# Convolution tap split across engines, router column sums in one PSUM bank, and earlier expert input transposes in the MoE loop

A Trainium2 kernel in Tile, reviewed for correctness before it was run.

## The reference

~~~python
import math
import jax, jax.numpy as jnp
from jax import lax
import numpy as np
D_MODEL = 1024
BATCH = 1
SEQ = 512
DEPTH = 2
N_A = DEPTH // 2
N_B = DEPTH - N_A
CONV_WIDTH = 31
N_HEADS = 8
HEAD_DIM = 64
V_DIM = 2 * HEAD_DIM
QK_WIDTH = 2 * N_HEADS * HEAD_DIM
V_WIDTH = N_HEADS * V_DIM
N_BUCKETS = 32
MAX_DISTANCE = 128
Q_BLOCK = 128
N_EXPERTS = 16
N_GROUPS = 4
EXPERTS_PER_GROUP = N_EXPERTS // N_GROUPS
TOP_K = 2
D_EXPERT = 512
ALPHA = (2.0 * DEPTH) ** 0.25
BETA = (8.0 * DEPTH) ** -0.25
LN_EPS = 1e-5
kernel_name = "yoco_conformer_diffattn_grouped_moe"
def layer_norm(x, g, b):
    xf = x.astype(jnp.float32)
    mu = jnp.mean(xf, -1, keepdims=True)
    var = jnp.mean(jnp.square(xf - mu), -1, keepdims=True)
    return ((xf - mu) * lax.rsqrt(var + LN_EPS) * g.astype(jnp.float32) + b.astype(jnp.float32)).astype(x.dtype)
def conformer_conv(x, w_pw1, b_pw1, w_dw, b_dw, g, b, w_pw2, b_pw2):
    h = x @ w_pw1 + b_pw1
    a, gate = jnp.split(h, 2, axis=-1)
    h = a * jax.nn.sigmoid(gate)
    h = lax.conv_general_dilated(
        h, w_dw[:, None, :].astype(h.dtype), window_strides=(1,),
        padding=[(CONV_WIDTH - 1, 0)],
        dimension_numbers=("NWC", "WIO", "NWC"),
        feature_group_count=D_MODEL) + b_dw
    h = jax.nn.silu(layer_norm(h, g, b))
    return h @ w_pw2 + b_pw2
def t5_bucket(n):
    n = jnp.maximum(n, 0)
    max_exact = N_BUCKETS // 2
    nf = jnp.maximum(n, 1).astype(jnp.float32)
    large = max_exact + (jnp.log(nf / max_exact) / math.log(MAX_DISTANCE / max_exact)
                         * (N_BUCKETS - max_exact)).astype(jnp.int32)
    large = jnp.minimum(large, N_BUCKETS - 1)
    return jnp.where(n < max_exact, n, large)
def diff_attention(x, k1, k2, v, w_q, lam_params, subln_g, w_o, rel_bias, layer_idx):
    bsz, seq, _ = x.shape
    n_blk = seq // Q_BLOCK
    lambda_init = 0.8 - 0.6 * math.exp(-0.3 * layer_idx)
    lp = lam_params.astype(jnp.float32)
    lam = jnp.exp(jnp.sum(lp[0] * lp[1])) - jnp.exp(jnp.sum(lp[2] * lp[3])) + lambda_init
    q = (x @ w_q).reshape(bsz, n_blk, Q_BLOCK, 2, N_HEADS, HEAD_DIM)
    q = jnp.transpose(q, (3, 1, 0, 4, 2, 5))
    scale = HEAD_DIM ** -0.5
    k_pos = jnp.arange(seq)
    def block(args):
        qb1, qb2, i = args
        q_pos = i * Q_BLOCK + jnp.arange(Q_BLOCK)
        rel = q_pos[:, None] - k_pos[None, :]
        bias = jnp.transpose(jnp.take(rel_bias, t5_bucket(rel), axis=0), (2, 0, 1)).astype(jnp.float32)
        causal = rel >= 0
        def probs(qb, k):
            s = jnp.einsum("bhqd,bhkd->bhqk", qb, k).astype(jnp.float32) * scale + bias
            return jax.nn.softmax(jnp.where(causal, s, -jnp.inf), axis=-1)
        a = probs(qb1, k1) - lam * probs(qb2, k2)
        return jnp.einsum("bhqk,bhkv->bhqv", a.astype(v.dtype), v)
    out = lax.map(block, (q[0], q[1], jnp.arange(n_blk)))
    out = jnp.transpose(out, (1, 0, 3, 2, 4)).reshape(bsz, seq, N_HEADS, V_DIM)
    of = out.astype(jnp.float32)
    of = of * lax.rsqrt(jnp.mean(jnp.square(of), -1, keepdims=True) + LN_EPS) * subln_g.astype(jnp.float32)
    of = of * (1.0 - lambda_init)
    return of.astype(x.dtype).reshape(bsz, seq, V_WIDTH) @ w_o
def grouped_moe(x, router_w, router_bias, w_gate, w_up, w_down):
    bsz, seq, d = x.shape
    x2 = x.reshape(-1, d)
    aff = jax.nn.sigmoid((x2 @ router_w).astype(jnp.float32))
    sel = (aff + router_bias.astype(jnp.float32)).reshape(-1, N_GROUPS, EXPERTS_PER_GROUP)
    grp_score = jnp.sum(lax.top_k(sel, 2)[0], -1)
    g_idx = jnp.argmax(grp_score, -1)
    in_grp = jnp.take_along_axis(sel, g_idx[:, None, None], axis=1)[:, 0]
    _, local = lax.top_k(in_grp, TOP_K)
    e_idx = g_idx[:, None] * EXPERTS_PER_GROUP + local
    w = jnp.take_along_axis(aff, e_idx, -1)
    w = w / jnp.sum(w, -1, keepdims=True)
    gates = jnp.sum(jax.nn.one_hot(e_idx, N_EXPERTS, dtype=jnp.float32) * w[..., None], axis=1)
    def step(acc, ew):
        g_e, wg_e, wu_e, wd_e = ew
        h = jax.nn.silu(x2 @ wg_e) * (x2 @ wu_e)
        return acc + (h @ wd_e) * g_e[:, None].astype(x2.dtype), None
    out, _ = lax.scan(step, jnp.zeros_like(x2), (gates.T, w_gate, w_up, w_down))
    return out.reshape(bsz, seq, d)
def setup_inputs(seed: int = 0) -> dict:
    key = jax.random.key(seed)
    ks = jax.random.split(key, 32)
    nrm = jax.random.normal
    D, f32 = D_MODEL, jnp.float32
    w_kv_k = nrm(ks[9], (D, QK_WIDTH), f32) * D ** -0.5
    w_kv_v = nrm(ks[10], (D, V_WIDTH), f32) * D ** -0.5 * BETA
    return {
        "x": nrm(ks[0], (BATCH, SEQ, D), f32),
        "a_w_pw1": nrm(ks[1], (N_A, D, 2 * D), f32) * D ** -0.5,
        "a_b_pw1": 0.02 * nrm(ks[2], (N_A, 2 * D), f32),
        "a_w_dw": nrm(ks[3], (N_A, CONV_WIDTH, D), f32) * CONV_WIDTH ** -0.5,
        "a_b_dw": 0.02 * nrm(ks[4], (N_A, D), f32),
        "a_ln_g": 1.0 + 0.02 * nrm(ks[5], (N_A, D), f32),
        "a_ln_b": 0.02 * nrm(ks[6], (N_A, D), f32),
        "a_w_pw2": nrm(ks[7], (N_A, D, D), f32) * D ** -0.5 * BETA,
        "a_b_pw2": 0.02 * nrm(ks[8], (N_A, D), f32),
        "w_kv": jnp.concatenate([w_kv_k, w_kv_v], axis=1),
        "b_w_q": nrm(ks[11], (N_B, D, QK_WIDTH), f32) * D ** -0.5,
        "b_lambda": 0.1 * nrm(ks[12], (N_B, 4, HEAD_DIM), f32),
        "b_subln_g": 1.0 + 0.02 * nrm(ks[13], (N_B, V_DIM), f32),
        "b_w_o": nrm(ks[14], (N_B, V_WIDTH, D), f32) * V_WIDTH ** -0.5 * BETA,
        "rel_bias": 0.5 * nrm(ks[15], (N_BUCKETS, N_HEADS), f32),
        "ln_mix_g": 1.0 + 0.02 * nrm(ks[16], (DEPTH, D), f32),
        "ln_mix_b": 0.02 * nrm(ks[17], (DEPTH, D), f32),
        "ln_ffn_g": 1.0 + 0.02 * nrm(ks[18], (DEPTH, D), f32),
        "ln_ffn_b": 0.02 * nrm(ks[19], (DEPTH, D), f32),
        "router_w": nrm(ks[20], (D, N_EXPERTS), f32) * D ** -0.5,
        "router_bias": 0.01 * nrm(ks[21], (N_EXPERTS,), f32),
        "moe_w_gate": nrm(ks[22], (DEPTH, N_EXPERTS, D, D_EXPERT), f32) * D ** -0.5,
        "moe_w_up": nrm(ks[23], (DEPTH, N_EXPERTS, D, D_EXPERT), f32) * D ** -0.5,
        "moe_w_down": nrm(ks[24], (DEPTH, N_EXPERTS, D_EXPERT, D), f32) * D_EXPERT ** -0.5 * BETA,
    }
def reference(x, a_w_pw1, a_b_pw1, a_w_dw, a_b_dw, a_ln_g, a_ln_b, a_w_pw2, a_b_pw2,
              w_kv, b_w_q, b_lambda, b_subln_g, b_w_o, rel_bias,
              ln_mix_g, ln_mix_b, ln_ffn_g, ln_ffn_b,
              router_w, router_bias, moe_w_gate, moe_w_up, moe_w_down):
    bsz, seq, _ = x.shape
    k1 = k2 = v = None
    for l in range(DEPTH):
        if l < N_A:
            mix = conformer_conv(x, a_w_pw1[l], a_b_pw1[l], a_w_dw[l], a_b_dw[l],
                                 a_ln_g[l], a_ln_b[l], a_w_pw2[l], a_b_pw2[l])
        else:
            if l == N_A:
                kv = x @ w_kv
                k = kv[..., :QK_WIDTH].reshape(bsz, seq, 2, N_HEADS, HEAD_DIM)
                k = jnp.transpose(k, (2, 0, 3, 1, 4))
                k1, k2 = k[0], k[1]
                v = jnp.transpose(kv[..., QK_WIDTH:].reshape(bsz, seq, N_HEADS, V_DIM), (0, 2, 1, 3))
            j = l - N_A
            mix = diff_attention(x, k1, k2, v, b_w_q[j], b_lambda[j], b_subln_g[j], b_w_o[j], rel_bias, l)
        x = layer_norm(ALPHA * x + mix, ln_mix_g[l], ln_mix_b[l])
        ffn = grouped_moe(x, router_w, router_bias, moe_w_gate[l], moe_w_up[l], moe_w_down[l])
        x = layer_norm(ALPHA * x + ffn, ln_ffn_g[l], ln_ffn_b[l])
    return x
_drawn_inputs = setup_inputs
def setup_inputs(seed=0):
    import zlib
    import numpy as np
    out = dict(_drawn_inputs(seed))
    spreads = {}
    factors = {'a_b_pw1': 3.638, 'b_subln_g': 4.482}
    for name, (base, spread) in spreads.items():
        noise = np.random.default_rng([zlib.crc32(name.encode()), seed]).standard_normal(out[name].shape)
        drawn = base * np.exp(spread * noise) if base else spread * noise
        out[name] = __import__('jax').numpy.asarray(drawn.astype(out[name].dtype))
    for name, factor in factors.items():
        out[name] = (out[name] * factor).astype(out[name].dtype)
    return out
~~~

## The kernel before

This version passed the check below.

Parts that the change does not touch are left out, as marked.

~~~python
import itertools
import math
from contextlib import ExitStack
import numpy as np
import concourse.bass as bass
import concourse.tile as tile
from concourse import mybir
from concourse._compat import with_exitstack
F32 = mybir.dt.float32
F32R = mybir.dt.float32r
F16 = mybir.dt.float16
I32 = mybir.dt.int32
AF = mybir.ActivationFunctionType
ALU = mybir.AluOpType
ET = mybir.EngineType
AX = mybir.AxisListType
PSUM = bass.MemoryType.PSUM
DRAM = bass.MemoryType.DRAM
P = 128
D = 1024
T = 512
NT = T // P
KC = D // P
TAPS = 31
HEADS = 8
E = 16
NG = 4
F = 512
EPS = 1e-5
ALPHA = 4.0 ** 0.25
LAM0 = 0.8 - 0.6 * math.exp(-0.3 * 1)
BIG = 1.0e30
MAX_EXTRA = 12
FIRST = ((0, 0), (1, 0), (0, 1), (2, 0), (1, 1), (0, 2), (2, 1), (1, 2), (2, 2))
RAW = 4
W_LOW = "VV" * 16
SEGS = {0: 'G31', 1: 'V31', 2: 'G31', 3: 'V31', 4: 'P31', 5: 'V31', 6: 'P24 V7', 7: 'V31'}
SEG_ORDER = (1, 4, 3, 0, 7, 5, 2, 6)
CV_BANKS = (4, 5, 6)
PE_BANKS = (0, 1, 2, 3)
STAT_BANKS = (2, 3, 7)
W1_LOW = 'VVGVGVVGVVVVVVVV'
HL_LOW = 'G'
W2_SLOT = (2, 3, 0, 1)
W2_LOW = 'VGGVGVGV'
LN_LOW = 'VVGGVVGG'
PRI = {'x': 3, 'w1': 0, 'diag': 2, 'prod': 0, 'add': 4, 'turn': 3, 'w2': 6, 'bp2': 8, 'gw': 3, 'conv': 5, 'tiny': 2, 'hh': 1}
LN_PARTS = ((3, 6, 2), (0, 4), (7, 1, 5))
FIRST_NORM = ("F", "F", "F", "GG", "VV", "GV", "F", "GG")
STATIC = 3
SMALL = (3, 5, 7, 9, 11, 13)
MID = 14
BY_RANK = (14, 4, 6, 8, 10, 12, 15, 3, 5, 7, 9, 11, 13)
CAP = [64 if i in SMALL else P for i in range(E)]
NORM_PRIO = 1
Y_BUFS = 1
IN_FLIGHT = 3
LAST = ("GG", "GG", "F", "F", "GG", "VV", "F", "F")
C_ID, C_TRI, C_IOTA, C_TID, C_TIE, C_EXP = 0, 128, 256, 384, 388, 404
C_HALF = 420
C_KROW, C_CAP, C_THR, C_KCOL, C_ECOL, C_ORD = 421, 437, 453, 460, 461, 462
C_W = 494
L_REL = 384
# ... lines 64 to 98 left out
class Plan:
    BETWEEN, DMA = .2, 2.0
# ... lines 101 to 139 left out
    SELF = {"DVE": .13, "POOL": .05, "ACT": .05}
# ... lines 141 to 153 left out
class Slab:
    def __init__(self, buf):
        self.buf, self.at = buf, 0
    def tile(self, shape):
        n = math.prod(shape[1:])
        v = self.buf[0:shape[0], self.at:self.at + n]
        self.at += n
        return v.rearrange("p (a b) -> p a b", b=shape[2]) if len(shape) == 3 else v
@with_exitstack
def trunk(ctx: ExitStack, tc, x, a_w_pw1, a_b_pw1, a_w_dw, a_b_dw, a_ln_g, a_ln_b, a_w_pw2, a_b_pw2,
# ... lines 164 to 167 left out
    V, A, G, S, PE = nc.vector, nc.scalar, nc.gpsimd, nc.sync, nc.tensor
# ... lines 169 to 172 left out
    cp = ctx.enter_context(tc.tile_pool(name="cp", bufs=1))
    ring = ctx.enter_context(tc.tile_pool(name="ring", bufs=1, reuse_waits="tile"))
    wide = ctx.enter_context(tc.tile_pool(name="wide", bufs=1, reuse_waits="tile"))
    pst = ExitStack()
    psum = {}
    def psum_plan(**tags):
        pst.close()
        p = pst.enter_context(tc.tile_pool(name=nm("ps"), bufs=1, space=PSUM, reuse_waits="tile"))
# ... lines 181 to 183 left out
    dr = ctx.enter_context(tc.tile_pool(name="dr", bufs=1, space=DRAM))
    def pbank(tag, shape):
        p, n = psum[tag]
        return p.tile(shape, F32, tag=tag, name=nm(tag), bufs=n)
# ... lines 188 to 195 left out
    def place(shape):
# ... lines 197 to 199 left out
        return pool.tile(shape, F32, tag=tag, name=nm("raw"), bufs=n)
    def load(src, shape, raw=None):
# ... lines 202 to 204 left out
        if len(under_way) >= IN_FLIGHT:
            for i in ins:
                tc.add_manual_dep(i, under_way[-IN_FLIGHT].name, mybir.DependencyInfo(
# ... lines 208 to 214 left out
    def two_parts(src, low):
        hi, lo = (ring.tile(list(src.shape), F32R, tag=t, name=nm(t), bufs=4) for t in ("hi", "lo"))
        split(hi, lo, src, low)
        return hi, lo
    def slots(pool):
        out = []
        for t in ("hi", "lo"):
            near = [ring.tile([P, 1024], F32R, tag=t, name=nm(t), bufs=4) for _ in range(4)]
            far = [pool.tile([P, 2048], F32, tag="c", name=nm(t), bufs=4).bitcast(F32R) for _ in range(2)]
# ... lines 224 to 232 left out
    xs = [dr.tile([T, D], F32, name=f"xs{i}") for i in range(2)]
    x1 = dr.tile([T, D], F32, name="x1")
    ys = [dr.tile([T, D], F32, name=f"ys{i}") for i in range(2)]
    brel = dr.tile([HEADS, P, L_REL], F32, name="brel")
    ident = cp.tile([P, P], F32, name="ident")
    A.dma_start(ident, cst[:, C_ID:C_ID + P])
    cs = cp.tile([P, C_W - C_TID], F32, name="cs")
# ... lines 240 to 245 left out
    mhalf = cp.tile([P, 8], F32, name="mhalf")
    V.memset(mhalf, -0.5)
    ones = cp.tile([P, P], F32, name="ones")
    V.memset(ones, 1.0)
    zero = cp.tile([P, 1], F32, name="zero")
    V.memset(zero, 0.0)
    ones16 = cp.tile([P, P], F16, name="ones16")
    V.memset(ones16, 1.0)
    tri16 = cp.tile([P, P], F16, name="tri16")
    iota1 = cp.tile([P, P], F16, name="iota1")
    with tc.tile_pool(name="wide0", bufs=1, reuse_waits="tile", side="right") as ip:
        c0 = ip.tile([P, 2 * P], F32, name="c0")
# ... lines 258 to 260 left out
    tidp = cp.tile([P, NT], F16, name="tidp")
    V.tensor_scalar(tidp, tid, 1.0, None, op0=ALU.add)
    rb = cp.tile([P, E], F32, name="rb")
# ... lines 264 to 278 left out
    def t4(name, shape, dt=F32):
        return cp.tile(shape, dt, tag=name, name=nm(name))
    def load_sigmoid(after):
        A.activation(cp.tile([P, 1], F32, tag="sgl", name=nm("sgl")), after, AF.Sigmoid)
    def route_tasks(plan, b, R, room):
# ... lines 284 to 294 left out
        def ranks(rank, key, n):
# ... lines 296 to 300 left out
            plan.add("DVE", .06 + n / 60, lambda: V.tensor_tensor(
                before, before, tie4[:, None].to_broadcast(full), op=ALU.is_gt), [], [rk, "before"])
            plan.add("DVE", .06 + n / 60, lambda: V.tensor_reduce(rank, before, axis=AX.X, op=ALU.add),
                     ["before"], [rk])
        plan.add("ACT", .15, lambda: A.activation(aff[:, b], lg[:, b], AF.Sigmoid, scale=-1.0), [("lg", b), "table"],
# ... lines 306 to 308 left out
        dve(.08, lambda: V.scalar_tensor_tensor(g4(o1), rank[:, b], 2.0, g4(sel), op0=ALU.is_lt, op1=ALU.mult))
        dve(.08, lambda: V.tensor_reduce(gs[:, b], g4(o1), axis=AX.X, op=ALU.add))
        ranks(gr[:, b:b + 1], gs[:, b:b + 1], 1)
        dve(.07, lambda: V.tensor_scalar(gr[:, b], gr[:, b], 0.0, None, op0=ALU.is_equal))
# ... lines 313 to 325 left out
        if last:
# ... lines 327 to 340 left out
            plan.add("ACT", 1.3, lambda: A.activation(cp.tile([P, 1], F32, tag="sgl", name=nm("sgl")), aff[:, b, 0:1],
# ... lines 342 to 426 left out
    def beyond_first(R, pool):
        def t(name, shape, dt=F32):
            return pool.tile(shape, dt, tag=name, name=nm(name), bufs=1)
        over, nb, has, nx, nxi = R["over"], t("nb", [P, E]), t("has", [P, 1]), t("nx", [P, 2]), t4("nxi", [P, 2], I32)
        full = [P, E, 7]
        many = pool.tile([P, NT, P], F16, tag="oh", name=nm("many"), bufs=3).rearrange("p a b -> p (a b)")
# ... lines 433 to 462 left out
    def norm_tasks(plan, b, r, hks, how, gains, gkeys, then=None, summed=None):
        add = plan.add
        st, mv, rs, nr = (cp.tile(sh, F32, tag="ln_" + t, name=nm("ln_" + t), bufs=4)
# ... lines 466 to 498 left out
    def raw_pool(side=None):
        return tc.tile_pool(name=nm("raw"), bufs=1, reuse_waits="tile", **({"side": side} if side else {}))
    def moe(l, R, xsrc, ydst, more, order, first):
        with ExitStack() as st:
            mp = st.enter_context(tc.tile_pool(name=f"moe{l}", bufs=2, reuse_waits="tile"))
# ... lines 504 to 507 left out
            def onehot(pcol, n=1):
                oh = mp.tile([P, NT, P], F16, tag="oh", name=nm("oh"), bufs=3)
# ... lines 510 to 514 left out
            def slot_rows(ips, n, tag="ix", bufs=8):
                pad = mp.tile([P, 4], F32, tag="pad", name=nm("pad"))
                ix = mp.tile([P, 4], I32, tag=tag, name=nm(tag), bufs=bufs)
                rows_of(ix[:, :n], pad[:, :n], ips)
                return ix
            def half_rows(ips, n, tag="hx", bufs=5):
                pad = mp.tile([P, 4], F32, tag="pad", name=nm("pad"))
                ix = mp.tile([P, 4], I32, tag=tag, name=nm(tag), bufs=bufs)
# ... lines 523 to 526 left out
            def slot_gates(gps, n, tag="sgate", bufs=8):
                sg = mp.tile([P, 4], F32, tag=tag, name=nm(tag), bufs=bufs)
                t = mp.tile([P, 4], F32, tag="sgt", name=nm("sgt"))
# ... lines 530 to 533 left out
            def gather(ixcol, i):
                if i % 2 not in xg_bufs:
                    xg_bufs[i % 2] = mp.tile([P, D], F32, name=f"xg{i}_{l}", bufs=1)
# ... lines 537 to 550 left out
            def new_xt():
                return [mp.tile([P, KC, P], F32R, tag=t, name=nm(t)) for t in ("xgh", "xgl")]
# ... lines 553 to 577 left out
            def gated(w, xT, between=None, sg=None):
                g = project(*xT, halves_in(w), between)
                if sg is None:
                    sg = mp.tile([P, F], F32, tag="sg", name=nm("sg"), bufs=1)
# ... lines 582 to 587 left out
            def turned(hh):
                hT = mp.tile([P, 4, P], F32R, tag="hTh", name=nm("hTh"), bufs=1)
                hL = mp.tile([P, 4, P], F32R, tag="hTl", name=nm("hTl"), bufs=1)
                hv = hh.rearrange("t (p j) -> t j p", j=4)
                pt = tbank([P, 4, P])
                for j in range(4):
# ... lines 594 to 596 left out
            def new_y():
                return mp.tile([P, D], F32, tag="y", name=nm("y"), bufs=Y_BUFS)
            def expert_out(wd, hT, hL, ixcol, gcol, y=None, third=V):
# ... lines 600 to 602 left out
                for n in range(2):
                    A.activation(y[:, n * 512:(n + 1) * 512], accs[n], AF.Copy, scale=gcol)
                G.indirect_dma_start(out=ydst[:, :], out_offset=bass.IndirectOffsetOnAxis(ap=ixcol, axis=0),
                                     in_=y, in_offset=None, bounds_check=T - 1, oob_is_err=False,
                                     compute_op=ALU.add)
# ... lines 608 to 647 left out
            def extra_block(j):
                def t(name, shape, dt=F32):
                    return mp.tile(shape, dt, tag=name, name=nm(name), bufs=1)
                nb = R["nb"]
                pre3 = mp.tile([P, NT, P], F16, tag="oh", name=nm("pre3"), bufs=3)
# ... lines 653 to 656 left out
                pre = t("pre", [P, E])
                V.tensor_reduce(pre, pre3, axis=AX.X, op=ALU.add)
                pin = t("pin", [P, E])
                V.tensor_tensor(pin, pre, nb, op=ALU.add)
# ... lines 661 to 665 left out
                V.tensor_tensor(s1, hot, R["pi"], op=ALU.mult)
                V.tensor_reduce(ev, s1, axis=AX.X, op=ALU.add)
                ei = t("ovei", [P, 1], I32)
                V.tensor_copy(ei, ev)
# ... lines 670 to 675 left out
                off = t("ovoff", [P, 1])
                V.tensor_reduce(off, s1, axis=AX.X, op=ALU.add)
                hot_b = hot[:, None, :].to_broadcast([P, NT, E])
                w3 = t("ovw3", [P, NT, E])
                pj = t("ovpj", [P, NT, 1])
                V.tensor_tensor(w3, R["pos"], hot_b, op=ALU.mult)
                V.tensor_reduce(pj, w3, axis=AX.X, op=ALU.add)
                V.tensor_scalar(pj, pj, off[:, 0:1], None, op0=ALU.subtract)
                gj = t("ovgj", [P, NT, 3], F16)
                gj32 = t("ovgj32", [P, NT, 3])
                for k in range(3):
                    V.tensor_tensor(w3, R["gp"][:, :, :, k], hot_b, op=ALU.mult)
                    V.tensor_reduce(gj32[:, :, k:k + 1], w3, axis=AX.X, op=ALU.add)
                V.tensor_copy(gj, gj32)
                oh = onehot(pj, 2)
# ... lines 691 to 718 left out
            def small_product(w, xs, between=None, hh=None):
                acc = both_in(xs, w, between)
                if hh is None:
                    hh = mp.tile([P, F], F32, tag="sg", name=nm("sg"), bufs=1)[0:64]
                A.activation(hh, acc[64:128], AF.Silu)
                V.tensor_tensor(hh, hh, acc[0:64], op=ALU.mult)
                return hh
            def small_turned(hh, hs):
                pt, v = tbank([P, 4, 64]), hh.rearrange("t (p j) -> t j p", j=4)
                for j in range(4):
                    PE.transpose(pt[:, j], v[:, j], ident[0:64, 0:64])
                A.activation(hs, pt, AF.Copy)
                return hs
            def small_out(w, hs, yo, ixcol, gcol, after=None):
# ... lines 733 to 738 left out
                with tc.issue_after(after) if after else ExitStack():
                    A.activation(yo, acc, AF.Copy, scale=gcol)
                G.indirect_dma_start(out=half_view(ydst), out_offset=bass.IndirectOffsetOnAxis(ap=ixcol, axis=0),
                                     in_=yo, in_offset=None, bounds_check=2 * T - 1, oob_is_err=False,
                                     compute_op=ALU.add)
            def run_block(blk, w):
                xs = turned_halves(blk["xg"], blk["xg"][:, 512:1024].rearrange("p (a b) -> p a b", a=4))
                y = new_y()
                hs = mp.tile([P, NT, P], F16, tag="oh", name=nm("hs"), bufs=3).rearrange("p a b -> p (a b)")
                hs = small_turned(small_product(w[:2], xs, hh=y[0:64, 0:F]), hs.bitcast(F32).rearrange("p (a b) -> p a b", a=4))
                small_out(w[2], hs, y[:, 512:1024], blk["ix"], blk["sg"])
            def run_extra(j):
# ... lines 751 to 786 left out
            groups = {1: [1, 4, 5], 2: [6, 7], 3: [8, 9], 5: [10, 11], 7: [12, 13], 9: [14, 15, "mid"]}
            sg, hh, hT = {}, {}, {}
            R["last"] = t4("last", [P, NT + 1])
            xT[0], rows[1] = (R["xT0"][:, 0], R["xT0"][:, 1]), R["ix1"]
# ... lines 791 to 793 left out
            def turn_x(e):
                if e in SMALL:
                    xs = mp.tile([P, KC, P], F32R, tag="xgl", name=nm("xgl")).bitcast(F32)
# ... lines 797 to 799 left out
            def turn_h(e):
                if e in SMALL:
                    hs = mp.tile([P, 4, P], F32R, tag="hTh", name=nm("hTh"), bufs=1).bitcast(F32)
                    hT[e] = small_turned(hh[e], hs.rearrange("p a b -> p (a b)")[:, 0:256].rearrange("p (a b) -> p a b", a=4))
                else:
                    hT[e] = turned(hh[e])
            def first_part(e, between=None):
                if e in SMALL:
                    hh[e] = small_product(weights_both(e), xT[e], between)
                else:
                    sg[e] = gated(weight(0, e), xT[e], between)
            first_part(0, R["places"])
            find_rows([0, 2], ohs)
            for e in range(E):
                if e + 1 < E:
                    turn_x(e + 1)
                for i in range(e + 2, min(e + 4, E)):
                    if i in rows and i not in ahd:
                        ahd[i] = (gather_halves if i in SMALL else gather)(rows[i], i)
                if e == MID:
                    ahd["mid"] = gather_halves(rows["mid"], 0)
                turned_x = nxt["low"]
                if e not in SMALL:
                    with tc.issue_after(nxt["hot"]) if e == 0 else ExitStack():
                        hh[e] = product(weight(1, e), xT[e], sg[e])
                if e == 0:
                    with tc.issue_after(turned_x):
# ... lines 827 to 829 left out
                for i in groups.get(e, ()):
                    if i == "mid":
                        beyond = mp.tile([P, NT, 1], F32, tag="mid", name=nm("mid"), bufs=1)
# ... lines 833 to 835 left out
                        ohs[i] = onehot(R["pos"][:, :, i:i + 1], 2 if i in SMALL else 1)
                if e + 1 < E:
                    first_part(e + 1, lambda: turn_h(e))
                else:
                    turn_h(e)
                    nxt["turned"] = nxt["high"]
                if e == 0:
                    with tc.issue_after(turned_x):
                        find([0, 2, 3], ohs)
                if e in groups:
                    find(groups[e], ohs)
                if e == 2:
                    with tc.issue_after(turned_x):
# ... lines 849 to 879 left out
    def rows_out(plan, l, b, z, zk, acc, turned, logit, rx, norm, last=False):
# ... lines 881 to 885 left out
        for n in range(2):
            pt, pk = turned[n]
            def turn(n=n, pt=pt):
                for j in range(4):
                    PE.transpose(pt[:, j], z[:, P * (4 * n + j):P * (4 * n + j + 1)], ident)
            add("PE", .43, turn, [(zk, n)], [pk], 1)
            add("ACT", .5, lambda n=n, pt=pt: A.activation(norm[rx][:, 4 * n:4 * n + 4], pt, AF.Copy), [pk, "late"],
                [(rx, n)])
# ... lines 894 to 899 left out
        def stats():
            st = cp.tile([P, 2, 6], F32, tag="ln_st", name=nm("ln_st"), bufs=4)
            for n in range(2):
                V.bn_stats(st[:, n], z[:, zs[n]])
            norm["mv", b] = cp.tile([P, 2], F32, tag="ln_mv", name=nm("ln_mv"), bufs=4)
            V.bn_aggr(norm["mv", b], st)
            norm["rs", b] = cp.tile([P, 1], F32, tag="ln_rs", name=nm("ln_rs"), bufs=4)
# ... lines 907 to 919 left out
    def pick_room(plan, R, more, keys):
        def take():
            pool, tag, n = more[2]
            R["xT0"] = pool.tile([P, 2, KC, P], F32R, tag=tag, name=nm("xT0"), bufs=n)
        plan.add("NONE", 0, take, [], keys + ["xT0"])
    def first_parts(plan, pieces):
        for i in range(2):
            for u in range(4):
                def part(k, u=u, i=i):
                    if not u and not k:
                        raw_of[i], pieces[i] = pieces[i], []
                    if u % 2 == 0 and not k:
                        pieces[i].append([ring.tile([P, 2, 512], F32R, tag=t, name=nm(t), bufs=4) for t in ("hi", "lo")])
# ... lines 933 to 944 left out
    m0 = m0_stack.enter_context(tc.tile_pool(name="m0", bufs=1, reuse_waits="tile"))
    xl, xh = (Halves([more0[2][0].tile([P, 4, T], F32R, tag="d", name=nm(s), bufs=4) for _ in range(2)])
              for s in ("xl", "xh"))
    xt = [m0.tile([P, D], F32, name=f"xt{b}") for b in range(NT)]
    ma = ma_stack.enter_context(tc.tile_pool(name="m0a", bufs=1, reuse_waits="tile"))
    h = ma.tile([P, KC, T + TAPS - 1], F32, name="hglu")
    wT = ma.tile([P, KC, 32], F32, name="wT")
    wTh = ma.tile([P, KC, 32], F32R, name="wTh")
    wTl = ma.tile([P, KC, 32], F32R, name="wTl")
    sig = ma.tile([P, T], F32, name="sig")
    hh = [ma.tile([P, T + TAPS - 1], F32R, name=nm("hh")) for _ in range(2)]
    hl = [ma.tile([P, T + TAPS - 1], F32R, name=nm("hl")) for _ in range(2)]
    prod = [ma.tile([P, T], F32, name=nm("prod")) for _ in range(3)]
    yb = [more0[1][0].tile([P, 4, T], F32, tag="b", name=nm("yconv"), bufs=2) for _ in range(2)]
    y = [yb[c // 4][:, c % 4] for c in range(KC)]
    raws = [ring.tile([P, 2048], F32, tag="raw", name=nm("raw"), bufs=RAW) for _ in range(4)]
    his, los = slots(wide)
    bk = [pbank("all", [P, 512]) for _ in range(8)]
    vt = cp.tile([P, 41], F32, name="vt")
    nlam = cp.tile([P, 1], F32, name="nlam")
    sub = cp.tile([P, 1], F32, name="sub")
    sums = cp.tile([P, 4, E], F32, name="gsum")
    gw = cp.tile([P, KC, 2, E], F32, name="gw")
    lg = cp.tile([P, NT, E], F32, tag="lg", name=nm("lg"))
# ... lines 969 to 986 left out
    vr, wr = slab.tile([41, P]), slab.tile([TAPS, D])
    rw, gb, gc = slab.tile([P, KC, E]), slab.tile([4 * KC, P]), slab.tile([P, 4 * KC])
    bw = slab.tile([P, 2 * KC, E]).rearrange("p (j l) e -> p j l e", l=2)
    lam4, lj = slab.tile([P, 4, 64]), slab.tile([P, 64])
    bp2 = slab2.tile([P, D])
    slab_in = [("y", c) for c in range(4, KC)]
    slab2_in = [("h", 6), ("h", 7)]
    def load_w1_half(i, u):
# ... lines 995 to 1002 left out
    for i, (dst, src) in enumerate([
            (vr[0:16], col(a_b_pw1[0])), (vr[16:24], col(a_b_dw[0])), (vr[24:32], col(a_ln_g[0])),
            (vr[32:40], col(a_ln_b[0])), (vr[40:41], b_subln_g)]):
        load_task(dst, src, ("vr", i), .1, 0, slab_in)
    load_task(wr, a_w_dw[0], "wr", .4, 0, slab_in)
    load_w1_half(0, 1)
    load_w1_half(1, 1)
    load_w1(2)
    load_w1(3)
    load_task(rb, router_bias[None, :].to_broadcast([P, E]), "rb", .1)
    load_task(lam4, b_lambda[0][None, :, :].to_broadcast([P, 4, 64]), "lam4", .4, 0, slab_in)
    load_task(bp2, a_b_pw2[0][None, :].to_broadcast([P, D]), "bp2", 1.46, 0, slab2_in)
    load_task(rw, router_w.rearrange("(j p) e -> p j e", p=P), "rw", .1, 0, slab_in)
    for i in range(4):
        load_task(gb[KC * i:KC * (i + 1)], (ln_mix_g, ln_mix_b)[i // 2][i % 2].rearrange("(j p) -> j p", p=P),
                  ("gb", i), .1, 0, slab_in)
    for b in rx:
        for hf in range(2):
            i = 2 * b + hf
            pt = v4(bk[i])
            def turn(b=b, hf=hf, pt=pt):
                for j in range(4):
                    c = 4 * hf + j
                    PE.transpose(pt[:, j], xt[b][:, P * c:P * (c + 1)], ident)
            add("PE", .85, turn, [(("xt", b), hf)], [("bk", i)])
            ks = slice(4 * hf, 4 * hf + 4)
            tsl = slice(P * b, P * (b + 1))
            split_tasks(plan, xh[:, ks, tsl], xl[:, ks, tsl], pt, 512, ("xh", hf, b), ("xl", hf, b), [("bk", i)])
    def tiny():
        def turn_v():
            PE.transpose(bk[7][:, 0:41], vr, ident[0:41, 0:41])
        add("PE", .1, turn_v, [("vr", i) for i in range(5)] + slab_in, [("bk", 7)], 1)
        add("DVE", .1, lambda: V.tensor_copy(vt, bk[7][:, 0:41]), [("bk", 7)], ["vt"], 1)
        for u in range(2):
            pt = bk[7][:, 64 + 128 * u:64 + 128 * (u + 1)].rearrange("p (a b) -> p a b", b=32)
            def turn_w(u=u, pt=pt):
                for j in range(4):
                    c = 4 * u + j
                    PE.transpose(pt[:, j, 0:TAPS], wr[:, c * P:(c + 1) * P], ident[0:TAPS, 0:TAPS])
            add("PE", .3, turn_w, ["wr"] + slab_in, [("bk", 7)], 1)
            add("DVE", .2, lambda u=u, pt=pt: V.tensor_copy(wT[:, 4 * u:4 * u + 4, 0:TAPS], pt[:, :, 0:TAPS]),
                [("bk", 7)], [("wT", u)], 1)
        tw = slice(0, TAPS)
        split_tasks(plan, wTh[:, :, tw], wTl[:, :, tw], wT[:, :, tw], 256, "wTh", "wTl", [("wT", 0), ("wT", 1)], "V", 3)
    l2 = cp.tile([P, 2], F32, name="l2")
# ... lines 1048 to 1060 left out
    def w1_parts(i):
        s = i % 4
        for u in range(2):
# ... lines 1064 to 1066 left out
            else:
                raw, key = raws[s].rearrange("p (k c) -> p k c", k=KC)[:, :, P * u:P * (u + 1)], [("raw", s)]
            split_tasks(plan, hi, lo, raw, 1024, ("hi", s, u), ("lo", s, u), key, W1_LOW[2 * i + u], PRI["w1"])
        if i + 4 < 8:
            load_w1(i + 4)
# ... lines 1072 to 1074 left out
    def w2_parts(i):
        s = W2_SLOT[i]
        for u in range(2):
            v = slice(1024 * u, 1024 * (u + 1))
            split_tasks(plan, his[s][u], los[s][u], raws[i][:, v], 1024, ("hi", s, u), ("lo", s, u), [("raw", i)],
                        W2_LOW[2 * i + u], PRI["w2"])
    for i in range(2):
        w1_parts(i)
    for q in range(4):
        for cc in range(2):
# ... lines 1085 to 1095 left out
            if c == 0:
                tiny()
                w1_parts(2)
                w1_parts(3)
# ... lines 1100 to 1106 left out
            if c == 0:
                add("ACT", .95, lambda: A.activation(bp2, bp2, AF.Copy, scale=1.0 / ALPHA), slab2_in, ["bp2"], 3)
                for b in rx:
                    add("POOL", 2.3, lambda b=b: G.tensor_tensor(xt[b], xt[b], bp2, op=ALU.add),
                        ["bp2"] + slab2_in, [(("xt", b), n) for n in range(2)], PRI["bp2"])
                add("PE", .1, lambda: PE.transpose(bk[7][:, 320:352], gb, ident[0:4 * KC, 0:4 * KC]),
                    [("gb", i) for i in range(4)] + slab_in, [("bk", 7)], 9)
                add("DVE", .1, lambda: V.tensor_copy(gc, bk[7][:, 320:352]), [("bk", 7)] + slab_in, ["gc"], 2)
                for k in range(4):
                    add("POOL", .4, lambda k=k: G.tensor_tensor(
                        (gw, bw)[k // 2][:, :, k % 2], rw, gc[:, KC * k:KC * k + KC, None].to_broadcast([P, KC, E]), op=ALU.mult),
                        ["rw", "gc"] + slab_in, [("gw", k)], PRI["gw"])
                pw = bk[7][:, 352:416].rearrange("p (a b) -> p a b", a=4)
                def gsums():
                    for k, w in enumerate((gw, bw)):
                        for j in range(KC):
                            PE.matmul(pw[:, 2 * k:2 * k + 2], ones, w[:, j], start=(j == 0), stop=(j == KC - 1))
                add("PE", .9, gsums, [("gw", k) for k in range(4)] + slab_in, [("bk", 7)], 9)
                add("DVE", .1, lambda: V.tensor_copy(sums, pw), [("bk", 7)], ["sums"], 9)
                for l in range(2):
                    rterms[l] = gw[:, :, l], sums[:, l], sums[:, 2 + l]
                add("DVE", .3, lam, ["lam4"] + slab_in, ["l2"], 9)
            if c == 1:
                w1_parts(4)
                w1_parts(5)
# ... lines 1132 to 1143 left out
    np_ = [0]
    def conv(c, segs):
        hk = [("h", c)]
        bias = vt[:, 16 + c:17 + c]
        wk = [("wT", 0), ("wT", 1)]
        at, w = None, 0
        for si, seg in enumerate(segs):
            eng, n = seg[0], int(seg[1:])
            lastseg = si == len(segs) - 1
            prio = PRI["conv"] + SEG_ORDER.index(c) / 10
            if eng == "P":
                i = next(hp)
                split_tasks(plan, hh[i], hl[i], h[:, c], T + 30, ("hh", i), ("hl", i), [("h", c)], HL_LOW, PRI["hh"])
                bank_ = next(pe_bank)
                w0 = w
                for s0 in range(w, w + n, 8):
# ... lines 1160 to 1163 left out
                    for d, wt, wn, k in ((dh, wTh, "wTh", kh), (dl, wTl, "wTl", kl)):
                        add("POOL", 2.0 * m / 16, lambda d=d, wt=wt, s0=s0, m=m: G.affine_select(
                            d[:, 0:m], wt.bitcast(F32)[:, c, s0:s0 + m, None].to_broadcast([P, m, P]),
                            pattern=[[0, m], [-1, P]], compare_op=ALU.is_equal, fill=0.0, base=0,
                            channel_multiplier=1), [wn], [k] + extra, PRI["diag"])
                    kk = [kh, kl]
                    for t0 in range(0, m, 2):
                        def taps(t0=t0, s0=s0, m=m, dh=dh, dl=dl, i=i, bank_=bank_, w0=w0, n=n):
                            for t in range(t0, min(t0 + 2, m)):
                                v = s0 + t
                                mm3(bk[bank_], dh[:, t], dl[:, t], hh[i][:, v:v + T], hl[i][:, v:v + T],
                                    v == w0, v == w0 + n - 1)
                        add("PE", .645 * min(2, m - t0), taps, kk + [("hh", i), ("hl", i)], [("bk", bank_)], prio)
                if lastseg or segs[si + 1][0] == "G":
                    at = ("y", c)
# ... lines 1179 to 1200 left out
            else:
                for v in range(w, w + n):
# ... lines 1203 to 1207 left out
                    else:
                        p = np_[0] % 3
                        np_[0] += 1
                        add("ACT", .61, lambda v=v, p=p: A.activation(prod[p], h[:, c, v:v + T], AF.Copy,
                                                                     scale=wT[:, c, v:v + 1]), hk + wk,
                            [("prod", p)], PRI["prod"])
                        add("POOL", 1.3, lambda p=p: G.tensor_tensor(y[c], y[c], prod[p], op=ALU.add),
                            [("prod", p)], [("y", c)], PRI["add"])
            w += n
    for c in SEG_ORDER:
        conv(c, SEGS[c].split())
    for i in range(4):
        w2_parts(i)
    add("ACT", 1.3, lambda: A.activation(l2, l2, AF.Exp), [], ["l2", "table"], 0)
    add("DVE", .3, nlam_of, ["l2", "vt"], ["nlam"], 9)
    add("ACT", 1.3, lambda: A.activation(cp.tile([P, 1], F32, tag="sgl", name="slu"), vt[:, 0:1], AF.Silu), [],
        ["table"], 0)
    st6 = cp.tile([P, NT, len(LN_PARTS), 6], F32, name="cst6")
    mv = cp.tile([P, NT, 2], F32, name="cmv")
    rs = cp.tile([P, NT], F32, name="crs")
    si = 0
    for q, part in enumerate(LN_PARTS):
        for b in rx:
            n = STAT_BANKS[si % len(STAT_BANKS)]
            si += 1
            pt = v4(bk[n])
            def turn(q=q, b=b, part=part, pt=pt):
                for j, c in enumerate(part):
                    PE.transpose(pt[:, j], y[c][:, P * b:P * (b + 1)], ident)
            add("PE", .107 * len(part), turn, [("y", c) for c in part], [("bk", n)], PRI["turn"])
            add("DVE", .15 * len(part) + .05, lambda q=q, b=b, part=part, pt=pt: V.bn_stats(
                st6[:, b, q], pt[:, 0:len(part)]), [("bk", n)], [("st", q, b)], 1)
# ... lines 1240 to 1245 left out
    PM, PR = 4, 5
    def spread(n, cols):
        for b in rx:
            PE.matmul(bk[n][:, P * b:P * (b + 1)], cols[:, b].to_broadcast([P, P]), ident, start=True, stop=True)
    add("PE", .86, lambda: spread(PM, mv[:, :, 0:1]), ["mv"], [("bk", PM)])
    add("PE", .86, lambda: spread(PR, rs[:, :, None]), ["rs"], [("bk", PR)])
    late = {"nr": cp.tile([P, 1], F32, name="nr0")}
    def change():
        ma_stack.close()
        mb = mb_stack.enter_context(tc.tile_pool(name="m0b", bufs=1, reuse_waits="tile"))
        more0[0] = (sm0.enter_context(raw_pool("right")), "a", 2)
        late.update(g=mb.tile([P, D], F32, name="g0"), b=mb.tile([P, D], F32, name="b0"))
        late.update({("rx", i): mb.tile([P, KC, P], F32, name=nm("rxT")) for i in range(2)})
        late["oh0"] = mb.tile([P, NT, P], F32, name=nm("oh0"))
        late["rel"] = mb.tile([33, HEADS], F32, name="rel")
        late["rh"] = mb.tile([P, 2, L_REL], F32, name="rh")
        late["oh1"] = late["rh"][:, 0, 0:256].bitcast(F16).rearrange("p (a b) -> p a b", b=P)
    ma_keys = [("h", c) for c in range(KC)] + [("wT", 0), ("wT", 1), "wTh", "wTl", "sig"] \
        + [(t, i) for t in ("hh", "hl") for i in range(2)] + [("prod", i) for i in range(3)]
    add("NONE", 0, change, [], ma_keys + ["late"])
    add("SP", 1.46, lambda: S.dma_start(late["g"], ln_mix_g[0][None, :].to_broadcast([P, D])), ["late"], ["ln_g"], 1)
# ... lines 1267 to 1271 left out
    add("SP", .5, bias_by_distance, ["late"], ["rel"], 1)
    add("PE", 1.3, lambda: PE.matmul(bk[7][0:HEADS, 0:L_REL], late["rel"], late["rh"][0:33, 0], start=True, stop=True),
        ["rel"], [("bk", 7)], 1)
    add("ACT", .4, lambda: A.activation(late["rh"][0:HEADS, 1], bk[7][0:HEADS, 0:L_REL], AF.Copy), [("bk", 7)], ["bb"], 1)
# ... lines 1276 to 1297 left out
    R = {}
# ... lines 1299 to 1319 left out
    def first_load(i):
        pool, tag, n = order0()[i % 15]
        raw = pool.tile([P, 4, F], F32, tag=tag, name=nm("raw"), bufs=n)
# ... lines 1323 to 1350 left out
    op = sb0.enter_context(tc.tile_pool(name="on0", bufs=1, reuse_waits="tile"))
    gf, bf = (op.tile([P, D], F32, name=nm("gbf")) for _ in range(2))
# ... lines 1353 to 1355 left out
    kq = [spk.tile([P, 2, 2, T], F32, tag="a", name=nm("kq"), bufs=2) for _ in range(2)]
    vv = [spv.tile([P, NT, 512], F32, tag="b", name=nm("vv"), bufs=2) for _ in range(2)]
# ... lines 1358 to 1363 left out
    cb = cst_.enter_context(tc.tile_pool(name="cmb0", bufs=1, reuse_waits="tile"))
    y15 = [cb.tile([P, 2, 512], F32R, name=nm("y15")) for _ in range(2)]
    to = cb.tile([P, NT, P], F32R, name="to0")
    raws = [ring.tile([P, 2048], F32, tag="raw", name=nm("raw"), bufs=RAW) for _ in range(2)] + nxt["wv"]
# ... lines 1368 to 1374 left out
    vv = [spv.tile([P, NT, 512], F32, tag="b", name=nm("vv"), bufs=2) for _ in range(2)]
    obs, xst, ats = ExitStack(), ExitStack(), ExitStack()
    obp = obs.enter_context(tc.tile_pool(name="m1v", bufs=1, side="right", reuse_waits="tile"))
    ob = [obp.tile([P, HEADS, P], F32, name=f"ob{i}") for i in rx]
    xp = xst.enter_context(tc.tile_pool(name="m1x", bufs=1, side="right", reuse_waits="tile"))
    xh = xp.tile([P, KC, T], F32R, name="xh1")
    xl = xp.tile([P, KC, T], F32R, name="xl1")
    psum_plan(all=8)
    bk = [pbank("all", [P, 512]) for _ in range(8)]
    lg = cp.tile([P, NT, E], F32, tag="lg", name=nm("lg"))
    late = {"nr": cp.tile([P, 1], F32, name="nr1")}
    plan = Plan()
    add = plan.add
    TP, PO, MM = 4, 5, (6, 7)
# ... lines 1389 to 1421 left out
    for b in rx:
# ... lines 1423 to 1427 left out
        def turn_half(n, b=b, r=r, hks=hks):
            pt, pk = v4(bk[2 * (b % 2) + n]), ("bk", 2 * (b % 2) + n)
            def turn():
                for j in range(4 * n, 4 * n + 4):
                    PE.transpose(pt[:, j - 4 * n], r[:, P * j:P * (j + 1)], ident)
# ... lines 1433 to 1439 left out
    def change():
# ... lines 1441 to 1444 left out
        at = ats.enter_context(tc.tile_pool(name="m1a", bufs=1, reuse_waits="tile"))
        late["bias"], pp = (dp.tile([P, 4, 512], F32, tag="d", name=nm("d"), bufs=2) for _ in range(2))
        late["bias"] = late["bias"].rearrange("p a (b c) -> p (a b) c", c=2 * P)
        late["p"] = [[pp[:, 2 * m + i] for i in range(2)] for m in range(2)]
        late["aT"] = [at.tile([P, 4, P], F32, name=nm("aT")) for _ in range(2)]
        late["oh0"] = late["aT"][0]
        late["oh1"] = late["aT"][1].rearrange("p a b -> p (a b)")[:, 0:256].bitcast(F16).rearrange("p (a b) -> p a b", b=P)
        late["junk"] = [at.tile([P, P], F32, name=nm("junk")) for _ in range(2)]
# ... lines 1453 to 1485 left out
    tiny = {k: [cp.tile([P, 2], F32, name=nm(k)) for _ in range(n)]
# ... lines 1487 to 1489 left out
    def unit(j, i, h):
# ... lines 1491 to 1520 left out
        add("DVE", .06 + nk / 800, lambda: V.scalar_tensor_tensor(
            p0()[:, 0:nk], p1()[:, 0:nk], cf[:, 0:1], p0()[:, 0:nk], op0=ALU.mult, op1=ALU.add),
            [("cf", u % 4), ("p", 1, u % 2)], [("p", 0, u % 2)], 1)
        def turn():
            for kb in range(i + 1):
                PE.transpose(v4(bk[TP])[:, kb], p0()[:, P * kb:P * (kb + 1)], ident)
# ... lines 1527 to 1581 left out
    def change_x():
        xst.close()
        ot = xst.enter_context(tc.tile_pool(name="m1o", bufs=1, side="right", reuse_waits="tile"))
        late["oh"] = [ot.tile([P, KC, P], F32R, name=nm("oTh")) for _ in range(2)]
        late["ol"] = [ot.tile([P, KC, P], F32R, name=nm("oTl")) for _ in range(2)]
        late.update(g=ot.tile([P, D], F32, name="g1"), b=ot.tile([P, D], F32, name="b1"))
        late["rx"] = ot.tile([P, KC, P], F32, name="rxT1")
        late["z"] = ot.tile([P, D], F32, name="z1")
# ... lines 1590 to 1594 left out
    def turned_out(i):
        q = i % 2
        for h0, nh in ((0, 4), (4, 2), (6, 2)):
# ... lines 1598 to 1600 left out
            pt = v4(bk[tb])[:, 0:nh]
            def turn(h0=h0, nh=nh, pt=pt):
                for k in range(nh):
                    PE.transpose(pt[:, k], ob[i][:, h0 + k], ident)
# ... lines 1605 to 1636 left out
    R = {}
# ... lines 1638 to 1642 left out
    def first_load(i):
        pool, tag, n = order1()[i % 13]
        raw = pool.tile([P, 4, F], F32, tag=tag, name=nm("raw"), bufs=n)
# ... lines 1646 to 1675 left out
    to = ring.tile([P, 2, 512], F32R, tag="hi", name=nm("to"), bufs=4)[:, 0].rearrange("p (b t) -> p b t", b=NT)
    y15 = [ring.tile([P, 2, 512], F32R, tag=t, name=nm(t), bufs=4) for t in ("hi", "lo")]
# ... lines 1678 to 1696 left out
_INS = ["x", "a_w_pw1", "a_b_pw1", "a_w_dw", "a_b_dw", "a_ln_g", "a_ln_b", "a_w_pw2", "a_b_pw2",
# ... lines 1698 to 1700 left out
def kernel(**inputs):
# ... lines 1702 to 1706 left out
    for name in _INS + ["cst", "relhot"]:
        a = np.ascontiguousarray({"cst": cst, "relhot": relhot}[name] if name in ("cst", "relhot") else inputs[name])
        arrays[f"in_{name}"] = a
        args.append(nc.dram_tensor(f"in_{name}", a.shape, mybir.dt.from_np(a.dtype), kind="ExternalInput").ap())
    args.append(nc.dram_tensor("out", (1, T, D), F32, kind="ExternalOutput").ap())
# ... lines 1712 to 1716 left out
~~~

## The change

The change rebalances three places to shorten the critical path. Channel block 6 of the depthwise convolution moves entirely to the tensor engine, and the last four taps of block 2 move from GpSimd to VectorE. The router gain and bias column sums become two wide matmuls into bank 7 followed by a VectorE reduction over the chunk axis, and they are scheduled earlier. In the expert loop, the transpose of the next expert's rows is issued one half-step sooner, right after the first projection of the expert before it.

~~~diff
--- before.py
+++ after.py
@@ -33,9 +33,9 @@
 MAX_EXTRA = 12
 FIRST = ((0, 0), (1, 0), (0, 1), (2, 0), (1, 1), (0, 2), (2, 1), (1, 2), (2, 2))
 RAW = 4
 W_LOW = "VV" * 16
-SEGS = {0: 'G31', 1: 'V31', 2: 'G31', 3: 'V31', 4: 'P31', 5: 'V31', 6: 'P24 V7', 7: 'V31'}
+SEGS = {0: 'G31', 1: 'V31', 2: 'G27 V4', 3: 'V31', 4: 'P31', 5: 'V31', 6: 'P31', 7: 'V31'}
 SEG_ORDER = (1, 4, 3, 0, 7, 5, 2, 6)
 CV_BANKS = (4, 5, 6)
 PE_BANKS = (0, 1, 2, 3)
 STAT_BANKS = (2, 3, 7)
@@ -43,9 +43,9 @@
 HL_LOW = 'G'
 W2_SLOT = (2, 3, 0, 1)
 W2_LOW = 'VGGVGVGV'
 LN_LOW = 'VVGGVVGG'
-PRI = {'x': 3, 'w1': 0, 'diag': 2, 'prod': 0, 'add': 4, 'turn': 3, 'w2': 6, 'bp2': 8, 'gw': 3, 'conv': 5, 'tiny': 2, 'hh': 1}
+PRI = {'x': 3, 'w1': 0, 'diag': 2, 'prod': 0, 'add': 4, 'turn': 3, 'w2': 6, 'bp2': 8, 'gw': 0, 'conv': 5, 'tiny': 2, 'hh': 1}
 LN_PARTS = ((3, 6, 2), (0, 4), (7, 1, 5))
 FIRST_NORM = ("F", "F", "F", "GG", "VV", "GV", "F", "GG")
 STATIC = 3
 SMALL = (3, 5, 7, 9, 11, 13)
@@ -809,11 +809,10 @@
                 else:
                     sg[e] = gated(weight(0, e), xT[e], between)
             first_part(0, R["places"])
             find_rows([0, 2], ohs)
+            turn_x(1)
             for e in range(E):
-                if e + 1 < E:
-                    turn_x(e + 1)
                 for i in range(e + 2, min(e + 4, E)):
                     if i in rows and i not in ahd:
                         ahd[i] = (gather_halves if i in SMALL else gather)(rows[i], i)
                 if e == MID:
@@ -838,8 +837,10 @@
                     first_part(e + 1, lambda: turn_h(e))
                 else:
                     turn_h(e)
                     nxt["turned"] = nxt["high"]
+                if e + 2 < E:
+                    turn_x(e + 2)
                 if e == 0:
                     with tc.issue_after(turned_x):
                         find([0, 2, 3], ohs)
                 if e in groups:
@@ -1109,21 +1110,24 @@
                 for b in rx:
                     add("POOL", 2.3, lambda b=b: G.tensor_tensor(xt[b], xt[b], bp2, op=ALU.add),
                         ["bp2"] + slab2_in, [(("xt", b), n) for n in range(2)], PRI["bp2"])
                 add("PE", .1, lambda: PE.transpose(bk[7][:, 320:352], gb, ident[0:4 * KC, 0:4 * KC]),
-                    [("gb", i) for i in range(4)] + slab_in, [("bk", 7)], 9)
-                add("DVE", .1, lambda: V.tensor_copy(gc, bk[7][:, 320:352]), [("bk", 7)] + slab_in, ["gc"], 2)
+                    [("gb", i) for i in range(4)] + slab_in, [("bk", 7)], 1)
+                add("DVE", .1, lambda: V.tensor_copy(gc, bk[7][:, 320:352]), [("bk", 7)] + slab_in, ["gc"], 0)
                 for k in range(4):
                     add("POOL", .4, lambda k=k: G.tensor_tensor(
                         (gw, bw)[k // 2][:, :, k % 2], rw, gc[:, KC * k:KC * k + KC, None].to_broadcast([P, KC, E]), op=ALU.mult),
                         ["rw", "gc"] + slab_in, [("gw", k)], PRI["gw"])
-                pw = bk[7][:, 352:416].rearrange("p (a b) -> p a b", a=4)
+                pw = bk[7].rearrange("p (k j c) -> p k j c", k=2, j=KC)
                 def gsums():
                     for k, w in enumerate((gw, bw)):
-                        for j in range(KC):
-                            PE.matmul(pw[:, 2 * k:2 * k + 2], ones, w[:, j], start=(j == 0), stop=(j == KC - 1))
-                add("PE", .9, gsums, [("gw", k) for k in range(4)] + slab_in, [("bk", 7)], 9)
-                add("DVE", .1, lambda: V.tensor_copy(sums, pw), [("bk", 7)], ["sums"], 9)
+                        PE.matmul(pw[:, k], ones, w.rearrange("p j l e -> p j (l e)"), start=True, stop=True)
+                def close_sums():
+                    for k in range(2):
+                        V.tensor_reduce(sums[:, 2 * k:2 * k + 2].rearrange("p l e -> p (l e)"),
+                                        pw[:, k].rearrange("p j c -> p c j"), axis=AX.X, op=ALU.add)
+                add("PE", .9, gsums, [("gw", k) for k in range(4)] + slab_in, [("bk", 7)], 2)
+                add("DVE", .7, close_sums, [("bk", 7)], ["sums"], 1)
                 for l in range(2):
                     rterms[l] = gw[:, :, l], sums[:, l], sums[:, 2 + l]
                 add("DVE", .3, lam, ["lam4"] + slab_in, ["l2"], 9)
             if c == 1:
~~~

## The check

The check is the build for the chip, then a run in the instruction-level simulator with its race detector on. The run must end, and the outputs must be finite and agree with the reference within bounds. The ways it can end:

A. it passes
B. a data race: two accesses to the same memory (SBUF, PSUM or DRAM) that nothing orders, a PSUM bank conflict among them
C. a semaphore race: a wait that different increments can meet, or an increment or clear that is not ordered with a wait and can change what the wait sees
D. deadlock or hang: instructions wait on each other for ever, whether the build finds the cycle, the simulator stops, or the run times out
E. NaN or inf turns up in an output or on the way
F. wrong values: finite, but they differ from the reference by more than the check allows
G. a read of memory that was never written or still holds another tile's data, or an access out of bounds
H. the build refuses the kernel: no space, an operand or instruction that the hardware rules do not allow, or a check of the builder such as low-precision accumulation
I. the chip stops the program with an error

## The review, before the run

**Router sums in bank 7.** This place changes the most.
- Shape: `pw = bk[7].rearrange("p (k j c) -> p k j c", k=2, j=KC)` gives 2 × 8 × 32 = 512 fp32, exactly one bank. Each matmul writes 256 contiguous columns.
- Right operand: `gw` is `[P, KC, 2, E]`, and `bw` has strides 32, 16, 1 for j, l, e. `"p j l e -> p j (l e)"` is therefore a legal merge for both.
- Flags: both matmuls use `start=True, stop=True` in one bank. By the Trainium skill's PSUM page, a start clears bits, not data, so the second does not harm the first half. `spread` already relies on this.
- Overlap: `pw` now covers columns 0:41 (`vt`), 64:320 (`wT`) and 320:352 (`gc`). All those producers and readers carry `("bk", 7)`. `tiny()` is added earlier in the `c == 0` trip, and `gsums` needs `gw`, which needs `gc`. The new priorities cannot pass a key dependency, and Tile also sees the real overlap.
- Reduction: the input is `[P, 32, 8]` after `"p j c -> p c j"` and the output is `[P, 32]`. The result lands at `sums[:, 2k+l, e]`, which matches `rterms[l] = gw[:, :, l], sums[:, l], sums[:, 2 + l]`. Everything is fp32.
- Slab lifetime: `bw` and `gc` live in the buffer of y[4..7]. Every task that touches them still lists `slab_in`. `close_sums` touches only PSUM and `sums`, so it needs no slab key.

**Expert loop.** `turn_x(1)` stays directly after `find_rows`. `turn_x(e + 2)` now runs in trip e, right after `first_part(e + 1, ...)`.
- Gather before use: trip e gathers `range(e + 2, min(e + 4, E))`. The old code turned expert i at the start of trip i-1, before that trip's gathers, so `ahd[i]` already had to exist by trip i-2. The new call follows trip i-2's gather. Rows agree: 3 is found in trip 0, 4 and 5 in trip 1, 6 and 7 in trip 2, 8 and 9 in trip 3, 10 in 5, 12 in 7, 14 in 9.
- `xg_bufs[i % 2]`: gather i can come as early as trip i-3, and `turn_x(i-2)` is now in trip i-4. The reader precedes the overwrite. "mid" takes buffer 0 in trip 14, and x14 is turned in trip 12.
- `xgh`/`xgl` have two slots. At the new call xT[e] has had its last reader, `product(weight(1, e), xT[e], sg[e])`, or for a small expert the earlier `small_product`. Only xT[e+1] is live, so there is no slot cycle.
- `turned_x = nxt["low"]` in trip 0 still names the turn of e+1, since `turn_x(1)` stays directly ahead of the loop. `issue_after` edges point only to instructions already traced.
- The last trip skips the call, so `nxt["turned"]` is unaffected.

**Convolution split.**
- 27 + 4 = 31 and P31 = 31, so every tap is covered once.
- Block 6 now takes the `lastseg` path that block 4 already exercised. Diagonal chunks are 8, 8, 8, 7, so the two P blocks use eight chunks in place of seven. Eight equals the number of half slots in each of `his` and `los`; the chunk selection itself is in omitted lines.
- `G27 V4` is the first G-then-V sequence. The GpSimd adds write `("y", c)` and the V taps must continue from `y[c]`. The visible P code sets `at = ("y", c)` ahead of a G segment, so `at` is meant to say where the partial sum lives. The V branch is not shown.
- Numerically, the rounding of the products of block 6's last seven taps and the summation order change. A router near-tie could in principle flip, but the shift is at fp32 rounding size.

**Space.** No new tiles are allocated.

**Least trusted place.** The G-to-V handover in `conv` and the eighth diagonal chunk, because both rest on code that is not visible.

Chances: A 87%, B 1%, C 1%, D 3%, E 1%, F 4%, G 1%, H 2%, I 0%.

Forecast: A

## The result

The version passed the check. It also gave the right result on a Trainium2 chip.

## Which parts matter

Each of these was run through the same check:

- the change without its part at lines 37 to 37 (from `SEGS = {0: 'G31', 1: 'V31', 2: 'G31', 3: 'V31', 4: 'P31', 5: 'V31', 6:`) of the kernel before: passed the check
- the change without its part at lines 47 to 47 (from `PRI = {'x': 3, 'w1': 0, 'diag': 2, 'prod': 0, 'add': 4, 'turn': 3, 'w2`) of the kernel before: passed the check
- the change without its part at lines 1119 to 1125 (from `pw = bk[7][:, 352:416].rearrange("p (a b) -> p a b", a=4)`) of the kernel before: passed the check

## Why

**Router sums.** The old `pw` sat in its own columns 352:416 of bank 7. The new one, `bk[7].rearrange("p (k j c) -> p k j c", k=2, j=KC)`, takes 2 × 8 × 32 = 512 fp32 columns. That is the whole bank, so it overlays the columns of the `vt`, `wT` and `gc` transposes.

For `gc` a data chain protects the overlay. `gsums` needs `gw` and `bw`, those need `gc`, and `gc` is the copy out of columns 320:352. For `vt` and `wT` the protection is the key `("bk", 7)` on both the transposes and the copies, with `tiny()` added to the plan earlier in the same `c == 0` trip. The planner's handling of keys is in lines left out above. A copy without that key could have been placed after `gsums` and read sums in place of taps. That case was not run.

Each half of the bank is one complete matmul with `start=True, stop=True`, so no accumulation is open when the other half starts. The read order is right: `"p j l e -> p j (l e)"` writes c = (l, e), and `"p j c -> p c j"` with `axis=AX.X` adds over j. The result fits `rterms[l] = gw[:, :, l], sums[:, l], sums[:, 2 + l]`. Reducing over c instead would give 8 values for a 32-column output.

The slab in y[4..7] stays safe because every printed task that reads or writes it keeps `slab_in`. `close_sums` reads only PSUM. Changed priorities move tasks within these keys.

**Expert loop.** The move is shorter than the diff suggests. The old order was `first_part(e + 1, ...)`, the `find` blocks of trip e, the `if e == 2` block and whatever loop lines are left out after it, then `turn_x(e + 2)` at the head of trip e+1, then that trip's gathers. The new order carries `turn_x(e + 2)` across that tail of trip e.

In the printed lines it needs nothing from that tail. The old call already came before trip e+1's gathers, so of the printed gathers those of trip e are the last that could fill `ahd[e + 2]`, and they precede the new call too. It also still follows `product(weight(1, e), xT[e], sg[e])`, the last reader of xT[e] for a large expert. With two slots for `xgh` and `xgl`, xT[e+1] is the one other printed holder that can still be live. Written ahead of that product, the call would, for a large expert after expert 0, have asked for a slot whose last reader came later in the code. That was not run.

**Convolution.** 27 + 4 = 31 and P31 = 31, so each tap is counted once. Block 6 takes the `lastseg` path that block 4 already used. The diagonals need 4 + 4 = 8 chunks. A `V4` that restarted from the bias would have dropped 27 taps.

**What the runs decide.** The full change passes, so the G-to-V handover and the eighth chunk work, though the lines that carry them are left out above. Restoring `SEGS`, `PRI` or the old sums, each alone, also passes. None of these parts is needed to make the others correct.

**What they leave open.** The expert-loop move and the priorities of the `gb` transpose and the `gc` copy were in every run with a part left out. The kernel before, without them, passed too. No run shows the numerical margin or the speed.

## On a chip

A simulator pass does not by itself settle what physical PSUM does when one bank is reused by transposes, two half-bank matmuls and later statistics. The Trainium skill's PSUM page says accumulation bits outlive a kernel and that mistakes there, like collided reads, can give wrong data. For this version the stated chip run gave the right result; no timing is shown.

## The review in hindsight

The forecast was right. For the sums, the deciding step was to list the columns that the widened `pw` now covers and to find for each the key or data chain that finishes its reader first. For the loop, it was to show that `ahd[i]` "already had to exist by trip i-2".

The loop argument could have been shorter: the call moves across the tail of a trip, that is the `find` blocks, the `if e == 2` block and any loop lines left out after it. The review left one consequence of that untouched. `turn_x(e + 2)` now comes before `find(groups[e])` in code order, so any PSUM slots the two share are taken in a new order. For the loop, the review's slot count covers `xgh` and `xgl` only. The pass shows that nothing deadlocks there.

For later trips, that `turned_x` "still names the turn of e+1" would also assume that no `find`, and none of the lines left out at the end of the trip, sets `nxt["low"]`, which the printed lines do not show.

The two places named as least trusted, the G-to-V handover and the eighth diagonal chunk, rested on lines left out above. The review said so and kept the doubt small. Both held.

## What to carry to other kernels

When a PSUM view grows over columns that other tasks used, list each old user of those columns and name the key or data dependency that finishes its read first. The skill's PSUM page adds that a start clears bits, not data, over the bank in the quadrants it writes, so it leaves the data of a matmul already complete in other columns alone but breaks an accumulation still open there. When a step moves in an unrolled loop, write the old and new orders side by side, and check every statement it crosses, the slots live at its new place, and any shared state such as `nxt["low"]` that the crossed statements may set or read.
